# A change to a kernel

A Trainium2 kernel in Tile. Each change is traced through the code before it is run; then its result is given, and at the end why.

## The inputs

From the reference program:

~~~python
D_MODEL = 1024
BATCH = 1
SEQ = 512
DEPTH = 2
N_MIXERS = 2
N_CONV_LAYERS = (DEPTH + 1) // 2
N_MLA_LAYERS = DEPTH // 2
N_DENSE_LAYERS = (DEPTH + 1) // 2
N_MOE_LAYERS = DEPTH // 2
CONV_WIDTH = 3
N_HEADS = 8
QK_NOPE_DIM = 128
QK_ROPE_DIM = 64
QK_HEAD_DIM = QK_NOPE_DIM + QK_ROPE_DIM
V_HEAD_DIM = 128
Q_LORA_RANK = 384
KV_LORA_RANK = 256
ROPE_THETA = 10000.0
Q_BLOCK = 128
D_FF_DENSE = 2816
N_EXPERTS = 8
TOP_K = 2
D_FF_EXPERT = 2048
EPS = 1e-6
kernel_name = "hybrid_shortconv_mla_moe_trunk"
_drawn_inputs = setup_inputs
def setup_inputs(seed: int = 0) -> dict:
    key = jax.random.key(seed)
    ks = jax.random.split(key, 24)
    f32 = jnp.float32
    res_scale = (2 * DEPTH) ** -0.5
    def w(k, shape, fan_in, extra=1.0):
        return jax.random.normal(k, shape, f32) * (fan_in ** -0.5) * extra
    def gain(k, shape):
        return 1.0 + 0.02 * jax.random.normal(k, shape, f32)
    x = jax.random.normal(ks[0], (BATCH, SEQ, D_MODEL), f32)
    start = jax.random.randint(ks[1], (BATCH, 1), 0, 4096, dtype=jnp.int32)
    positions = (start + jnp.arange(SEQ, dtype=jnp.int32)[None, :]).astype(jnp.int32)
    return {
        "x": x,
        "positions": positions,
        "norm_mix": gain(ks[2], (DEPTH, D_MODEL)),
        "norm_ffn": gain(ks[3], (DEPTH, D_MODEL)),
        "conv_w_in": w(ks[4], (N_CONV_LAYERS, D_MODEL, 3 * D_MODEL), D_MODEL),
        "conv_w": w(ks[5], (N_CONV_LAYERS, CONV_WIDTH, D_MODEL), CONV_WIDTH),
        "conv_w_out": w(ks[6], (N_CONV_LAYERS, D_MODEL, D_MODEL), D_MODEL, res_scale),
        "mla_w_down": w(ks[7], (N_MLA_LAYERS, D_MODEL, Q_LORA_RANK + KV_LORA_RANK + QK_ROPE_DIM), D_MODEL),
        "mla_q_a_norm": gain(ks[8], (N_MLA_LAYERS, Q_LORA_RANK)),
        "mla_kv_a_norm": gain(ks[9], (N_MLA_LAYERS, KV_LORA_RANK)),
        "mla_w_uq": w(ks[10], (N_MLA_LAYERS, Q_LORA_RANK, N_HEADS * QK_HEAD_DIM), Q_LORA_RANK),
        "mla_w_ukv": w(ks[11], (N_MLA_LAYERS, KV_LORA_RANK, N_HEADS * (QK_NOPE_DIM + V_HEAD_DIM)), KV_LORA_RANK),
        "mla_q_norm": gain(ks[12], (N_MLA_LAYERS, QK_HEAD_DIM)),
        "mla_k_norm": gain(ks[13], (N_MLA_LAYERS, QK_HEAD_DIM)),
        "mla_w_o": w(ks[14], (N_MLA_LAYERS, N_HEADS * V_HEAD_DIM, D_MODEL), N_HEADS * V_HEAD_DIM, res_scale),
        "ffn_w_gate": w(ks[15], (N_DENSE_LAYERS, D_MODEL, D_FF_DENSE), D_MODEL),
        "ffn_w_up": w(ks[16], (N_DENSE_LAYERS, D_MODEL, D_FF_DENSE), D_MODEL),
        "ffn_w_down": w(ks[17], (N_DENSE_LAYERS, D_FF_DENSE, D_MODEL), D_FF_DENSE, res_scale),
        "moe_router": w(ks[18], (N_MOE_LAYERS, D_MODEL, N_EXPERTS), D_MODEL),
        "moe_w_gate": w(ks[19], (N_MOE_LAYERS, N_EXPERTS, D_MODEL, D_FF_EXPERT), D_MODEL),
        "moe_w_up": w(ks[20], (N_MOE_LAYERS, N_EXPERTS, D_MODEL, D_FF_EXPERT), D_MODEL),
        "moe_w_down": w(ks[21], (N_MOE_LAYERS, N_EXPERTS, D_FF_EXPERT, D_MODEL), D_FF_EXPERT, res_scale),
    }
def setup_inputs(seed=0):
    import zlib
    import numpy as np
    out = dict(_drawn_inputs(seed))
    spreads = {}
    factors = {'norm_ffn': 2.747,
     'mla_q_a_norm': 8.0,
     'mla_kv_a_norm': 7.525,
     'mla_q_norm': 8.0,
     'mla_k_norm': 8.0}
    for name, (base, spread) in spreads.items():
        noise = np.random.default_rng([zlib.crc32(name.encode()), seed]).standard_normal(out[name].shape)
        drawn = base * np.exp(spread * noise) if base else spread * noise
        out[name] = __import__('jax').numpy.asarray(drawn.astype(out[name].dtype))
    for name, factor in factors.items():
        out[name] = (out[name] * factor).astype(out[name].dtype)
    return out
~~~

## The kernel

This version passes the check below. Parts that the changes do not touch are left out, as marked.

~~~python
import math
from contextlib import ExitStack
from itertools import chain
import concourse.bass as bass
import concourse.tile as tile
from concourse import mybir
from concourse.bass import ds
from concourse._compat import with_exitstack
F32 = mybir.dt.float32
F32R = mybir.dt.float32r
BF16 = mybir.dt.bfloat16
I32 = mybir.dt.int32
AF = mybir.ActivationFunctionType
ALU = mybir.AluOpType
AX = mybir.AxisListType
PSUM = bass.MemoryType.PSUM
DRAM = bass.MemoryType.DRAM
P = 128
T = 512
D = 1024
NB = D // P
TB = T // P
EPS = 1e-6
H = 8
NE = 8
CAP = 152
HC = CAP // 2
ROWS = 640
NF = 16
CW = 2176
NFS = 4
TW = 16
V_MIX0, V_FFN0, V_MIX1, V_FFN1 = 0, 8, 16, 24
V_CONV = 32
V_QA = 56
V_KVA = 59
V_QN = 61
V_KN = 62
NV = 63
class Stream:
    def __init__(self, nc, raw_pool, pool, chunks, ahead, raws):
        self.nc, self.raw_pool, self.pool, self.chunks = nc, raw_pool, pool, chunks
        self.ahead, self.raws = ahead, raws
        self.limit = self.raw_limit = len(chunks)
        self.n_raw = self.n_split = self.n_lo = 0
        self.raw, self.hi, self.lo = {}, {}, {}
        self.k, self.j, self.manual = -1, TW, False
        self.raw_0 = self.raws2 = 0
    def load(self, parts=None):
        src, w, _ = self.chunks[self.n_raw]
        wt = CW if self.chunks[self.n_raw][2] is F32R else w
        slot = (self.n_raw - self.raw_0) % (self.raws + self.raws2)
        pool, n = (self.raw_pool, self.raws) if slot < self.raws else (self.raw_pool2, self.raws2)
        t = pool.tile([P, wt], F32, name="w_raw", tag="w_raw", bufs=n)
        self.raw[self.n_raw] = t
        self.n_raw += 1
        if parts is None:
            self.nc.sync.dma_start(t[:, :w], src)
            return
        a = 0
        for n in parts:
            self.nc.sync.dma_start(t[:, a:a + n], src[:, a:a + n])
            a += n
            yield
    def split_hi(self):
        k = self.n_split
        _, w, lo_dt = self.chunks[k]
        wt = CW if lo_dt is F32R else w
        hi = self.pool.tile([P, wt], F32R, name="w_hi", tag="w_hi", bufs=self.ahead + 1)
        self.nc.scalar.copy(hi[:, :w], self.raw[k][:, :w])
        self.hi[k] = hi
        self.n_split += 1
    def split_lo(self):
        k = self.n_lo
        _, w, lo_dt = self.chunks[k]
        wt = CW if lo_dt is F32R else w
        lo = self.pool.tile([P, wt], lo_dt, name="w_lo", tag="w_lo", bufs=self.ahead + 1)
        self.nc.vector.tensor_tensor(lo[:, :w], self.raw.pop(k)[:, :w], self.hi[k][:, :w].bitcast(F32), ALU.subtract)
        self.lo[k] = lo
        self.n_lo += 1
    def split(self, parts=None):
        if parts is None:
            self.split_hi()
            self.split_lo()
            return
        k = self.n_split
        raw = self.raw.pop(k)
        hi = self.hi[k] = self.pool.tile([P, CW], F32R, name="w_hi", tag="w_hi", bufs=self.ahead + 1)
        lo = self.lo[k] = self.pool.tile([P, CW], F32R, name="w_lo", tag="w_lo", bufs=self.ahead + 1)
        self.n_split += 1
        self.n_lo += 1
        a = 0
        for n in parts:
            s = slice(a, a + n)
            self.nc.scalar.copy(hi[:, s], raw[:, s])
            self.nc.vector.tensor_tensor(lo[:, s], raw[:, s], hi[:, s].bitcast(F32), ALU.subtract)
            a += n
            yield
    def chunk(self):
        self.k += 1
        if self.manual:
            return self.hi[self.k], self.lo[self.k]
        while self.n_split < min(self.k + self.ahead + 1, self.limit):
            while self.n_raw < min(self.n_split + self.raws, self.raw_limit):
                list(self.load())
            list(self.split())
        self.hi.pop(self.k - 1, None)
        self.lo.pop(self.k - 1, None)
        return self.hi[self.k], self.lo[self.k]
    def block(self):
        if self.j == TW:
            self.chunk()
            self.j = 0
        s = slice(self.j * P, (self.j + 1) * P)
        self.j += 1
        return self.hi[self.k][:, s], self.lo[self.k][:, s]
class Blocks:
    def __init__(self, tiles):
        self.tiles = tiles
    def __getitem__(self, idx):
        return self.tiles[idx[1] // 4][idx[0], idx[1] % 4, idx[2]]
@with_exitstack
def hybrid_trunk_kernel(ctx, tc, xT_in, pos_in, vecs_in, rope_g, invf_in, ident_in, cst_in, info_in, dslot_in, gain_in,
                        tab_init, w_a, w_hp, w_o, router_in, w_moe, out):
    nc = tc.nc
    mm = nc.tensor.matmul
    act = nc.scalar.activation
    tt = nc.vector.tensor_tensor
    ts = nc.vector.tensor_scalar
    stt = nc.vector.scalar_tensor_tensor
    cpool = ctx.enter_context(tc.tile_pool(name="cpool", bufs=1))
    spool = ctx.enter_context(tc.tile_pool(name="spool", bufs=2))
    dram = ctx.enter_context(tc.tile_pool(name="dram", bufs=1, space=DRAM))
    NA = 52
    chunks = [(w_a[i], 2048, F32R) for i in range(NA)]
    for n in ("h0", "h1", "h2", "o0", "h3", "o1", "o2", "o3"):
        i = int(n[1])
        chunks.append((w_hp[i], 2176, F32R) if n[0] == "h" else (w_o[i], 2048, F32R))
    assert len(chunks) == NA + 8
    n_dense = len(chunks)
    chunks += [(w_moe[i], 2048, BF16) for i in range(NE * 24)]
    xctx, wctx = ExitStack(), ExitStack()
    def right(c, name):
        return c.enter_context(tc.tile_pool(name=name, bufs=1, side="right"))
    xT = right(ctx, "xtpool").tile([P, NB, T], F32, name="xT")
    xpool = right(xctx, "xpool")
    ws = Stream(nc, right(wctx, "rpool"), right(wctx, "wpool"), chunks, 1, 2)
    ws.limit = n_dense
    ws.raw_limit = n_dense
    vec = cpool.tile([P, NV], F32, name="vec")
    parts = [384] * 5 + [128], [256, 384, 384, 1024]
    first = chain(ws.load(parts[0]), ws.load(parts[1]))
    for kb in range(NB):
        next(first)
        if kb == 0:
            nc.sync.dma_start(vec, vecs_in)
        if kb == 5:
            next(first)
        nc.sync.dma_start(xT[:, kb, :], xT_in[:, kb, :])
    list(first)
    ident = cpool.tile([P, P], F32, name="ident")
    ones = cpool.tile([P, P], F32, name="ones")
    nc.vector.memset(ones, 1.0)
    mhalf = cpool.tile([P, 16], F32, name="mhalf")
    nc.vector.memset(mhalf, -0.5)
    ones_b = cpool.tile([P, P], BF16, name="ones_b")
    nc.vector.memset(ones_b, 1.0)
    ident_b = cpool.tile([P, P], BF16, name="ident_b")
    tri = cpool.tile([P, P], BF16, name="tri")
    mask_b = cpool.tile([P, P], BF16, name="mask_b")
    info = cpool.tile([P, TB, 3 + 3 * NE], BF16, name="info")
    rest = cpool.tile([P, 76 + CAP], F32, name="rest")
    dslot = cpool.tile([HC, 2], F32, name="dslot")
    rhl = cpool.tile([P, NB, 2 * NE], F32R, name="rhl")
    def constants(pool):
        nc.sync.dma_start(ident, ident_in)
        tri_f = pool.tile([P, P], F32, name="trif", bufs=1)
        nc.gpsimd.dma_start(tri_f, cst_in[:, 0:P])
        mask_f = pool.tile([P, P], F32, name="maskf", bufs=1)
        nc.gpsimd.dma_start(mask_f, cst_in[:, P:2 * P])
        rt = pool.tile([P, NB, NE], F32, name="rt", bufs=1)
        nc.gpsimd.dma_start(rt, router_in)
        inf = pool.tile([P, TB, 3], F32, name="inf", bufs=1)
        nc.gpsimd.dma_start(inf, info_in)
        nc.gpsimd.dma_start(rest, cst_in[:, 2 * P:])
        nc.gpsimd.dma_start(dslot, dslot_in)
        nc.vector.tensor_copy(tri, tri_f)
        nc.vector.tensor_copy(mask_b, mask_f)
        nc.vector.tensor_copy(ident_b, ident)
        nc.vector.tensor_copy(info[:, :, 0:3], inf)
        tt(rt, rt, vec[:, V_FFN1:V_FFN1 + NB][:, :, None].to_broadcast([P, NB, NE]), ALU.mult)
        nc.scalar.copy(rhl[:, :, 0:NE], rt)
        tt(rhl[:, :, NE:], rt, rhl[:, :, 0:NE].bitcast(F32), ALU.subtract)
        zero = pool.tile([P, T], F32, name="zero", tag="t1")
        nc.vector.memset(zero, 0.0)
        for i in range(2):
            nc.gpsimd.dma_start(out[T:T + P, i * T:(i + 1) * T], zero)
            nc.gpsimd.dma_start(out[T + P:T + CAP, i * T:(i + 1) * T], zero[0:CAP - P])
    def rsqrt_s(out_t, m):
        n = 1
        for d in m.shape[1:]:
            n *= d
        h = mhalf[:, 0:n]
        if len(m.shape) == 3:
            h = h.rearrange("p (a b) -> p a b", a=m.shape[1])
        nc.gpsimd.tensor_tensor(out_t, m, h, ALU.pow)
    def col(i):
        return vec[:, i:i + 1]
    def block3(ps, kc, n, xh, xl):
        wh, wl = ws.block()
        mm(ps, wh, xh[:, kc, :], start=kc == 0, stop=False)
        mm(ps, wh, xl[:, kc, :], start=False, stop=False)
        mm(ps, wl, xh[:, kc, :], start=False, stop=kc == n - 1)
    def row3(ps, n, xh, xl):
        for kc in range(n):
            block3(ps, kc, n, xh, xl)
    def rsqrt(out_t, m, tmp):
        nc.scalar.sqrt(out_t, m)
        nc.vector.reciprocal(out_t, out_t)
        tt(tmp, out_t, out_t, ALU.mult)
        tt(tmp, tmp, m, ALU.mult)
        ts(tmp, tmp, -0.5, 1.5, op0=ALU.mult, op1=ALU.add)
        tt(out_t, out_t, tmp, ALU.mult)
    def quarter(part, i, dt=F32R):
        return xpool.tile([P, 4, T], dt, name=f"x{part}{i}", tag=f"x{part}{i}")
    def arena(part):
        return Blocks([quarter(part, i) for i in range(2)])
    def new_xs():
        return arena("h"), arena("l"), xpool.tile([P, T], F32, name="acc")
    def sumsq(acc, kb, src, pool):
        if kb == 0:
            act(acc, src, AF.Square)
        else:
            sq = pool.tile([P, T], F32, name="sq", tag="sq")
            act(sq, src, AF.Square)
            tt(acc, acc, sq, ALU.add)
    def split_x(xs, kb, g, pool):
        xh, xl, acc = xs
        act(xh[:, kb, :], xT[:, kb, :], AF.Copy, scale=col(g + kb))
        stt(xl[:, kb, :], xT[:, kb, :], col(g + kb), xh[:, kb, :].bitcast(F32), op0=ALU.mult, op1=ALU.subtract)
        sumsq(acc, kb, xT[:, kb, :], pool)
    def tok_sums(ps, acc):
        for tb in range(TB):
            mm(ps[:, tb:tb + 1], acc[:, tb * P:(tb + 1) * P], ones[:, 0:1], start=True, stop=True)
    rctx = ExitStack()
    rope_pool = rctx.enter_context(tc.tile_pool(name="rope", bufs=1))
    with tc.tile_pool(name="dn", bufs=1) as dn, tc.tile_pool(name="dt", bufs=2) as dt, \
            tc.tile_pool(name="dps", bufs=8, space=PSUM) as dps:
        def psum():
            return dps.tile([P, T], F32, name="ps", tag="ps")
        def norm_bcast(acc):
            ps = psum()
            mm(ps, ones, acc, start=True, stop=True)
            m = dt.tile([P, T], F32, name="t1")
            ts(m, ps, 1.0 / D, EPS, op0=ALU.mult, op1=ALU.add)
            r = dt.tile([P, T], F32, name="rb")
            rsqrt(r, m, dt.tile([P, T], F32, name="t2"))
            return r
        warm = dt.tile([P, T], BF16, name="warm", bufs=1)
        nc.vector.memset(warm, 0.0)
        ps = psum()
        for i in range(10):
            mm(ps, warm[:, 0:P], warm, start=i == 0, stop=i == 9)
        xs = new_xs()
        rows0 = [psum() for _ in range(3)]
        first = chain(ws.split(parts[0]), ws.split(parts[1]))
        for kb in range(NB):
            next(first)
            if kb == 5:
                next(first)
            split_x(xs, kb, V_MIX0, dt)
            for ps in rows0:
                block3(ps, kb, NB, xs[0], xs[1])
        list(first)
        assert ws.k == 1 and ws.j == 8
        gh = dn.tile([P, 11, T], F32R, name="ah")
        gl = dn.tile([P, 11, T], F32R, name="al")
        vpad = [dn.tile([P, T + 2], F32, name=f"vp{i}") for i in range(2)]
        for t in vpad:
            nc.vector.memset(t[:, 0:2], 0.0)
        for i in range(NB):
            pc, pu, pb = rows0 if i == 0 else [psum() for _ in range(3)]
            if i:
                row3(pc, NB, xs[0], xs[1])
                row3(pu, NB, xs[0], xs[1])
                row3(pb, NB, xs[0], xs[1])
            if i == 0:
                r = norm_bcast(xs[2])
                r2 = dn.tile([P, T], F32, name="r2")
                tt(r2, r, r, ALU.mult)
            c = dt.tile([P, T], F32, name="t1")
            tt(c, pc, r2, ALU.mult)
            vp = vpad[i % 2]
            tt(vp[:, 2:], pu, c, ALU.mult)
            y = dt.tile([P, T], F32, name="t2")
            act(y, vp[:, 0:T], AF.Copy, scale=col(V_CONV + i))
            stt(y, vp[:, 1:T + 1], col(V_CONV + 8 + i), y, op0=ALU.mult, op1=ALU.add)
            stt(y, vp[:, 2:T + 2], col(V_CONV + 16 + i), y, op0=ALU.mult, op1=ALU.add)
            b = dt.tile([P, T], F32, name="t1")
            tt(b, pb, r, ALU.mult)
            tt(y, y, b, ALU.mult)
            nc.scalar.copy(gh[:, i, :], y)
            tt(gl[:, i, :], y, gh[:, i, :].bitcast(F32), ALU.subtract)
            if i == 1:
                tables = rope_tables(tc, rope_pool, dt, pos_in, invf_in, rope_g)
                constants(dt)
        xs = new_xs()
        for fo in range(NB):
            ps = psum()
            row3(ps, NB, gh, gl)
            tt(xT[:, fo, :], ps, xT[:, fo, :], ALU.add)
            split_x(xs, fo, V_FFN0, dt)
        for half in range(2):
            ah = dn.tile([P, 11, T], F32R, name="ah")
            al = dn.tile([P, 11, T], F32R, name="al")
            for f in range(11):
                pg, pu = psum(), psum()
                row3(pg, NB, xs[0], xs[1])
                row3(pu, NB, xs[0], xs[1])
                if half == 0 and f == 0:
                    r = norm_bcast(xs[2])
                g = dt.tile([P, T], F32, name="t1")
                tt(g, pg, r, ALU.mult)
                act(g, g, AF.Silu)
                u = dt.tile([P, T], F32, name="t2")
# ... lines 326 to 331 left out
            for fo in range(NB):
# ... lines 333 to 335 left out
                if half == 1:
                    split_x(xs, fo, V_MIX1, dt)
    mctx = ExitStack()
    mp = mctx.enter_context(tc.tile_pool(name="mp", bufs=1))
    mps = mctx.enter_context(tc.tile_pool(name="mps", bufs=1, space=PSUM))
    def psum(tag="fs"):
        return mps.tile([P, T], F32, name=tag, tag=tag, bufs=NFS if tag == "fs" else 8 - NFS)
    def small(shape, name, bufs=2):
        return spool.tile([P] + shape, F32, name=name, tag=f"s_{name}", bufs=bufs)
    m1ctx = ExitStack()
    mt = m1ctx.enter_context(tc.tile_pool(name="m1", bufs=2))
    ch = mp.tile([P, 5, T], F32R, name="ch")
    cl = mp.tile([P, 5, T], F32R, name="cl")
    acc_q = mt.tile([P, T], F32, name="acc_q", bufs=1)
    acc_kv = mt.tile([P, T], F32, name="acc_kv", bufs=1)
    m = cpool.tile([P, 12], F32, name="m12")
    rs = cpool.tile([P, 12], F32, name="rs12")
    r1sq = cpool.tile([P, 4], F32, name="r1sq")
    r1, s_cq, s_ckv = rs[:, 0:4], rs[:, 4:8], rs[:, 8:12]
    def down_row(i):
        ps = psum("ps")
        row3(ps, NB, xs[0], xs[1])
        g = V_QA + i
        act(ch[:, i, :], ps, AF.Copy, scale=col(g))
        sumsq(acc_q if i < 3 else acc_kv, i if i < 3 else i - 3, ps, mt)
        stt(cl[:, i, :], ps, col(g), ch[:, i, :].bitcast(F32), op0=ALU.mult, op1=ALU.subtract)
# ... lines 362 to 377 left out
    kr_raw = mt.tile([P, T], F32, name="kr_raw")
# ... lines 379 to 381 left out
    kr_t = mt.tile([P, TB, 64], F32, name="kr_t")
# ... lines 383 to 388 left out
    ssr = cpool.tile([P, 4], F32, name="ssr")
    junk = mt.tile([P, 192], F32, name="junk", bufs=1)
# ... lines 391 to 393 left out
    def rope(dst, src, tb4, nh, which):
        t = [tables[:, which, i, :, None, :].to_broadcast([P, TB, nh, 32]) for i in range(4)]
        a = mt.tile([P, TB, nh, 32], F32, name="ra", tag="ra", bufs=1)
        b = mt.tile([P, TB, nh, 32], F32, name="rb2", tag="rb2", bufs=1)
# ... lines 398 to 401 left out
        a = mt.tile([P, TB, nh, 32], F32, name="ra", tag="ra", bufs=1)
        b = mt.tile([P, TB, nh, 32], F32, name="rb2", tag="rb2", bufs=1)
# ... lines 404 to 406 left out
    kr = mp.tile([P, TB, 1, 64], F32, name="kr")
    rope(kr, kr_t[:, :, None, :], TB, 1, 1)
    def bc(ap, shape):
        return ap[:, :, None].to_broadcast(shape)
    def split_ps(hi, lo, ps, g=None):
        if g is None:
            nc.scalar.copy(hi, ps)
            tt(lo, ps, hi.bitcast(F32), ALU.subtract)
        else:
            act(hi, ps, AF.Copy, scale=g)
            stt(lo, ps, g, hi.bitcast(F32), op0=ALU.mult, op1=ALU.subtract)
# ... lines 418 to 420 left out
    sc2 = cpool.tile([P, 8], F32, name="sc2")
    tt(sc2, rs[:, 4:12], rs[:, 4:12], ALU.mult)
    m1ctx.close()
    mt = mctx.enter_context(tc.tile_pool(name="mt", bufs=2))
    o_ar = [quarter(part, 0) for part in "hl"]
    qk_ar = [quarter(part, 1) for part in "hl"]
    b8 = [P, TB, 2]
    class Pair:
        def __init__(s, hp):
            s.hp = hp
            s.n_h, s.n_o = (0, 1, 2, 4)[hp], (3, 5, 6, 7)[hp]
            s.o = [t[:, 2 * (hp % 2):2 * (hp % 2) + 2, :] for t in o_ar]
            s.qr = [t[:, hp % 2, :] for t in qk_ar]
            s.kr = [t[:, 2 + hp % 2, :] for t in qk_ar]
            s.qT, s.kT, s.pt = {}, {}, {}
        def begin(s):
            s.w = ws.hi[NA + s.n_h], ws.lo[NA + s.n_h]
            s.q_sb = mp.tile([P, TB, 2, 192], F32, name="q_sb")
            s.k_sb = mp.tile([P, TB, 2, P], F32, name="k_sb")
            s.v = [mt.tile([P, TB, 2, P], F32R, name=n) for n in ("vh", "vl")]
            s.ssq, s.ssk = small([TB, 2], "ssq"), small([TB, 2], "ssk")
        def proj_kv(s, tb, tag):
# ... lines 443 to 445 left out
            for kc in range(2):
                w_s = slice(1152 + kc * 512, 1152 + (kc + 1) * 512)
                mm(ps, ch[:, 3 + kc, t_s], wh[:, w_s], start=kc == 0, stop=False)
                mm(ps, ch[:, 3 + kc, t_s], wl[:, w_s], start=False, stop=False)
                mm(ps, cl[:, 3 + kc, t_s], wh[:, w_s], start=False, stop=kc == 1)
            pv = ps.rearrange("p (h k d) -> p h k d", h=2, k=2)
            nc.scalar.copy(s.k_sb[:, tb], pv[:, :, 0, :])
            for h in range(2):
                junk = mt.tile([P, 192], F32, name="junk", bufs=1)
                act(junk[:, 0:P], pv[:, h, 0, :], AF.Square, accum_out=s.ssk[:, tb, h:h + 1])
            split_ps(s.v[0][:, tb], s.v[1][:, tb], pv[:, :, 1, :], s_ckv[:, tb:tb + 1])
        def proj_q(s, tb, tag):
# ... lines 458 to 460 left out
            for kc in range(3):
                w_s = slice(kc * 384, (kc + 1) * 384)
                mm(ps[:, 0:384], ch[:, kc, t_s], wh[:, w_s], start=kc == 0, stop=False)
                mm(ps[:, 0:384], ch[:, kc, t_s], wl[:, w_s], start=False, stop=False)
                mm(ps[:, 0:384], cl[:, kc, t_s], wh[:, w_s], start=False, stop=kc == 2)
            nc.scalar.copy(s.q_sb[:, tb], ps[:, 0:384].rearrange("p (h d) -> p h d", h=2))
            for h in range(2):
                junk = mt.tile([P, 192], F32, name="junk", bufs=1)
                act(junk, ps[:, h * 192:(h + 1) * 192], AF.Square, accum_out=s.ssq[:, tb, h:h + 1])
        def k_scales(s):
# ... lines 471 to 478 left out
            s.krh = mp.tile([P, TB, 2, 64], F32, name="krh")
            for h in range(2):
                nc.gpsimd.tensor_tensor(s.krh[:, :, h, :], kr[:, :, 0, :],
                                        s_k[:, :, h:h + 1].to_broadcast([P, TB, 64]), ALU.mult)
            for h in range(2):
                nc.gpsimd.tensor_tensor(s.k_sb[:, :, h, :], s.k_sb[:, :, h, :],
                                        a_k[:, :, h:h + 1].to_broadcast([P, TB, P]), ALU.mult)
        def q_scales(s):
            s_q = small([TB, 2], "s_q")
            ssq = s.ssq
            s.qro = mp.tile([P, TB, 2, 64], F32, name="qro")
            rope(s.qro, s.q_sb[:, :, :, 128:192], TB, 2, 0)
            tt(ssq, ssq, bc(sc2[:, 0:4], b8), ALU.mult)
            ts(ssq, ssq, 1.0 / 192, EPS, op0=ALU.mult, op1=ALU.add)
            rsqrt_s(s_q, ssq)
            tt(s_q, s_q, bc(s_cq, b8), ALU.mult)
            ts(s_q, s_q, 192.0 ** -0.5, None, op0=ALU.mult)
            s.s_q = s_q
        def prepare(s, tag="fs"):
# ... lines 498 to 505 left out
            for h in range(2):
                s.qT[h] = [mt.tile([P, T], F32R, name=n) for n in ("qTh", "qTl")]
                s.kT[h] = [mt.tile([P, T], F32R, name=n) for n in ("kTh", "kTl")]
# ... lines 509 to 512 left out
        def transposed(s, dst, src, g):
            ps = psum()
            for tb in range(TB):
                nc.tensor.transpose(ps[:, tb * P:(tb + 1) * P], src(tb), ident)
            split_ps(dst[0], dst[1], ps, g)
        def scores(s, h, qb):
            if qb == 0:
                s.pt = [mp.tile([P, TB, T], F32R, name=n) for n in ("pth", "ptl")]
# ... lines 521 to 525 left out
            for a, b in ((0, 0), (0, 1), (1, 0)):
                mm(ps[:, 0:n], s.qT[h][a][:, q_s], s.kT[h][b][:, 0:n], start=i == 0, stop=False)
                i += 1
            for a, b in ((0, 0), (0, 1), (1, 0)):
                mm(ps[:, 0:n], s.qr[a][rp, q_s], s.kr[b][rp, 0:n], start=False, stop=False)
            mm(ps[:, q_s], ident_b, mask_b, start=False, stop=True)
            mx = small([1], "mx", 4)
            nc.vector.tensor_reduce(mx, ps[:, 0:n], axis=AX.X, op=ALU.max)
            sq_ap = s.s_q[:, qb, h:h + 1]
            ts(mx, mx, sq_ap, -1.0, op0=ALU.mult, op1=ALU.mult)
            p = mt.tile([P, T], F32, name="p", bufs=3)
# ... lines 537 to 542 left out
        def probs(s, h, qb, p):
            n = (qb + 1) * P
            q_s = slice(qb * P, n)
            pt = psum("ps")
            for kb in range(qb + 1):
                nc.tensor.transpose(pt[:, kb * P:(kb + 1) * P], p[:, kb * P:(kb + 1) * P], ident)
            split_ps(s.pt[0][:, 0:qb + 1, q_s], s.pt[1][:, 0:qb + 1, q_s],
                     pt[:, 0:n].rearrange("p (k q) -> p k q", q=P))
        def values(s, h):
            ps = psum("ps")
            vh, vl = s.v
            for kb in range(TB):
                k_s = slice(kb * P, T)
                mm(ps[:, k_s], vh[:, kb, h, :], s.pt[0][:, kb, k_s], start=kb == 0, stop=False)
                mm(ps[:, k_s], vh[:, kb, h, :], s.pt[1][:, kb, k_s], start=False, stop=False)
                mm(ps[:, k_s], vl[:, kb, h, :], s.pt[0][:, kb, k_s], start=False, stop=kb == TB - 1)
            split_ps(s.o[0][:, h, :], s.o[1][:, h, :], ps)
        def head_mm(s, ps, fo, h, first=True, last=True):
            b_s = slice((2 * fo + h) * P, (2 * fo + h + 1) * P)
            mm(ps, s.wo[0][:, b_s], s.o[0][:, h, :], start=first, stop=False)
            mm(ps, s.wo[0][:, b_s], s.o[1][:, h, :], start=False, stop=False)
            mm(ps, s.wo[1][:, b_s], s.o[0][:, h, :], start=False, stop=last)
        def out_rows(s, heads):
            s.wo = ws.hi[NA + s.n_o], ws.lo[NA + s.n_o]
            for fo in range(NB):
                ps = psum()
                for h in heads:
                    s.head_mm(ps, fo, h, h == heads[0], h == heads[-1])
                tt(xT[:, fo, :], ps, xT[:, fo, :], ALU.add)
        def attend(s, h):
            p = {}
            for qb in range(TB + 1):
                if qb < TB:
                    p[qb] = s.scores(h, qb)
                if qb:
                    s.probs(h, qb - 1, p[qb - 1])
            s.values(h)
    def next_chunk():
        if ws.n_raw < ws.raw_limit:
            list(ws.load())
        list(ws.split())
# ... lines 584 to 597 left out
    acc = xpool.tile([P, T], F32, name="acc")
    mctx.close()
    rctx.close()
    mraw = ctx.enter_context(tc.tile_pool(name="mraw", bufs=1, reuse_waits="tile"))
    wmoe = ctx.enter_context(tc.tile_pool(name="wmoe", bufs=1, reuse_waits="tile"))
    fp = ctx.enter_context(tc.tile_pool(name="fp", bufs=2, reuse_waits="tile"))
    octx, pctx = ExitStack(), ExitStack()
    ot = octx.enter_context(tc.tile_pool(name="ot", bufs=2, reuse_waits="tile"))
    ips = ctx.enter_context(tc.tile_pool(name="ips", bufs=1, space=PSUM, reuse_waits="tile"))
    lps = pctx.enter_context(tc.tile_pool(name="lps", bufs=1, space=PSUM, reuse_waits="tile"))
    ops = pctx.enter_context(tc.tile_pool(name="ops", bufs=5, space=PSUM, reuse_waits="tile"))
    plt = lps.tile([P, T], F32, name="plt")
    misc = lps.tile([P, T], F32, name="misc")
# ... lines 611 to 613 left out
    ws.k, ws.raw_pool, ws.raws, ws.raw_limit = n_dense - 1, mraw, 5, len(chunks)
    ws.raw_0, ws.raws2 = n_dense, 1
    for _ in range(5):
        list(ws.load())
    man = ExitStack()
    man.enter_context(tc.manual_schedule())
    split = {}
    def logits(fo):
        xh, xl = split.pop(fo)
        mm(plt[0:2 * NE, :], rhl[:, fo, :], xh, start=fo == 0, stop=False)
        mm(plt[0:NE, :], rhl[:, fo, 0:NE], xl, start=False, stop=fo == NB - 1)
    for fo in range(NB):
        ps = ops.tile([P, T], F32, name="ps", tag="ps")
# ... lines 627 to 630 left out
        xh = ot.tile([P, T], F32R, name="xhr", bufs=3)
        xl = ot.tile([P, T], F32R, name="xlr", bufs=3)
# ... lines 633 to 637 left out
        sq = acc if fo == 0 else ot.tile([P, T], F32, name="sq", tag="sq")
        act(sq, xT[:, fo, :], AF.Square)
        if 0 < fo < NB - 1:
            nc.gpsimd.tensor_tensor(acc, acc, sq, ALU.add)
    tt(xl, xT[:, NB - 1, :], xh.bitcast(F32), ALU.subtract)
    tr = [[None, quarter(part, 1)] for part in "hl"]
    hps = []
    def rows_mm(i):
        hf, tb = divmod(i, TB)
        ps = ops.tile([P, T], F32, name="ps", tag="ps")
        hps.append(ps)
        for j in range(4):
            nc.tensor.transpose(ps[:, j * P:(j + 1) * P], xT[:, hf * 4 + j, tb * P:(tb + 1) * P], ident)
    def rows_ev(i):
        hf, tb = divmod(i, TB)
        hi, lo = tr[0][hf][:, tb, :], tr[1][hf][:, tb, :]
        act(hi, hps[i], AF.Copy, scale=r3[:, tb:tb + 1])
        stt(lo, hps[i], r3[:, tb:tb + 1], hi.bitcast(F32), op0=ALU.mult, op1=ALU.subtract)
# ... lines 656 to 660 left out
    lgt = ot.tile([2 * NE, T], F32, name="lgt", bufs=1)
# ... lines 662 to 666 left out
    for tb in range(TB):
        t_s = slice(tb * P, (tb + 1) * P)
        mm(pss[:, tb:tb + 1], acc[:, t_s], ones[:, 0:1], start=tb == 0, stop=tb == TB - 1)
    octx.close()
    wctx.close()
    gctx = ExitStack()
    gpool = right(gctx, "gpool")
    gain = gpool.tile([P, D], F32, name="gain")
    nc.gpsimd.dma_start(gain, gain_in)
    class Expert:
        def __init__(s, block_row, slot):
            s.block_row, s.slot = block_row, slot
        def select(s, e, eng):
            s.oh = fp.tile([P, TB, CAP], BF16, name="oh", bufs=1)
            for tb in range(TB):
                eng.tensor_scalar(s.oh[:, tb, :], iota, pos[:, tb, e:e + 1], None, op0=ALU.is_equal)
        def find(s, e):
            ps = ips.tile([P, 2, 2, 4], F32, name="ip")
            for k, c in enumerate((0, 3 + 3 * e)):
                for hf in range(2):
                    for tb in range(TB):
                        mm(ps[0:HC, k, hf, 0:3], s.oh[:, tb, hf * HC:(hf + 1) * HC], info[:, tb, c:c + 3],
                           start=tb == 0 and hf == 0 and k == 0, stop=tb == TB - 1 and hf == 1 and k == 1)
            s.place(ps[0:HC])
        def place(s, pv):
            idf = fp.tile([HC, 2, 2], F32, name="idf", bufs=2)
            s.ids = fp.tile([HC, 2, 2], I32, name="ids", bufs=2)
            nc.vector.tensor_reduce(idf[:, :, 0], pv[:, 0, :, 0:2], axis=AX.X, op=ALU.add)
            tt(idf[:, :, 1], pv[:, 0, :, 2], dslot, ALU.mult)
            tt(idf[:, :, 1], idf[:, :, 0], idf[:, :, 1], ALU.subtract)
            tt(idf[:, :, 1], idf[:, :, 1], dslot, ALU.add)
            nc.vector.tensor_copy(s.ids, idf)
            s.src = lambda hf: s.ids[:, hf, 0:1]
            s.dst = lambda hf: s.ids[:, hf, 1:2]
            s.gate = fp.tile([HC, 2], F32, name="gate", bufs=3)
            nc.vector.tensor_reduce(s.gate, pv[:, 1, :, 0:3], axis=AX.X, op=ALU.add)
            s.gate_ap = lambda hf: s.gate[:, hf:hf + 1]
        def gather(s):
            s.xr = late[0].tile([HC, 2, D], F32, name="xr")
            for hf in range(2):
                nc.gpsimd.indirect_dma_start(
                    out=s.xr[:, hf, :], out_offset=None, in_=hrow,
                    in_offset=bass.IndirectOffsetOnAxis(ap=s.src(hf), axis=0))
        def hold(s):
            s.xe, s.xb = xe2[:, :, s.slot], xb2[:, :, s.slot]
        def load_mm(s, g):
            if g == 0:
                s.hold()
            f0, f1 = ((0, 3), (3, 6), (6, 8))[g]
            ps = tps.tile([P, T], F32, name="tp", tag="tp")
            s.pv = ps[:, 0:(f1 - f0) * CAP].rearrange("p (f s) -> p f s", s=CAP)
            for f in range(f0, f1):
                for hf in range(2):
                    nc.tensor.transpose(s.pv[:, f - f0, hf * HC:(hf + 1) * HC],
                                        s.xr[:, hf, f * P:(f + 1) * P], ident[0:HC, 0:HC])
        def load_ev(s, g):
            f0, f1 = ((0, 3), (3, 6), (6, 8))[g]
            nc.scalar.copy(s.xe[:, f0:f1, 0, :], s.pv)
            nc.scalar.copy(s.xb[:, f0:f1, :], s.pv)
            tt(s.xe[:, f0:f1, 1, :], s.pv, s.xe[:, f0:f1, 0, :].bitcast(F32), ALU.subtract)
        def row(s, ps, hl, n, x2, xb, flip, late=()):
            order = [k for k in range(n) if k not in late]
            for kcs in (order, list(late)):
                for part in ((1, 0) if flip else (0, 1)):
                    for i, p in enumerate(ps):
                        for kc in kcs:
                            first = kc == order[0] and part == (1 if flip else 0)
                            final = kc == (late or order)[-1] and part == (0 if flip else 1)
                            if part == 0:
                                mm(p[:, 0:2 * CAP], hl[i][kc][0], x2[:, kc, :, :], start=first, stop=final)
                            else:
                                mm(p[:, 0:CAP], hl[i][kc][1], xb[:, kc, :], start=first, stop=final)
        def hidden_mm(s, f, flip):
            if f == 0:
                s.ae = ep2.tile([P, NF, 2, CAP], F32R, name="ae", bufs=1)
                s.ab = ep2.tile([P, NF, CAP], BF16, name="ab", bufs=1)
            s.ps = gps.tile([P, 2, T], F32, name="gu", tag="gu")
            b = s.block_row(2 * NB)
            s.row([s.ps[:, 0], s.ps[:, 1]], [b[0:NB], b[NB:]], NB, s.xe, s.xb, flip)
        def hidden_add(s):
            s.p2 = ep2.tile([P, 2, CAP], F32, name="p2")
            nc.scalar.copy(s.p2, s.ps[:, :, CAP:2 * CAP])
            tt(s.p2, s.ps[:, :, 0:CAP], s.p2, ALU.add)
        def hidden_gate(s):
            s.sg = ep2.tile([P, CAP], F32, name="sg")
            act(s.sg, s.p2[:, 0], AF.Silu)
            tt(s.sg, s.sg, s.p2[:, 1], ALU.mult)
        def hidden_split(s, f):
            nc.scalar.copy(s.ae[:, f, 0, :], s.sg)
            tt(s.ae[:, f, 1, :], s.sg, s.ae[:, f, 0, :].bitcast(F32), ALU.subtract)
            nc.scalar.copy(s.ab[:, f, :], s.sg)
        def down_mm(s, fo, flip):
            if fo == 0:
                s.y = late[0].tile([P, NB, CAP], F32, name="y")
            if fo % 2 == 0:
                s.ps = gps.tile([P, 2, T], F32, name="gu", tag="gu")
            s.row([s.ps[:, fo % 2]], [s.block_row(NF)], NF, s.ae, s.ab, flip, (NF - 1,) if fo == 0 else ())
        def down_add(s, fo):
            p2 = ep2.tile([P, 2, CAP], F32, name="p2")
            nc.scalar.copy(p2, s.ps[:, :, CAP:2 * CAP])
            tt(s.y[:, fo - 1:fo + 1, :], s.ps[:, :, 0:CAP], p2, ALU.add)
        def store_mm(s, g):
            if g == 0:
                s.yt = late[0].tile([HC, 2, D], F32, name="yt", bufs=1)
            hf, q = divmod(g, 2)
            s.tp = tps.tile([P, T], F32, name="tp", tag="tp")
            for i in range(4):
                nc.tensor.transpose(s.tp[0:HC, i * P:(i + 1) * P], s.y[:, q * 4 + i, hf * HC:(hf + 1) * HC], ident)
        def store_ev(s, g):
            hf, q = divmod(g, 2)
            act(s.yt[:, hf, q * T:(q + 1) * T], s.tp[0:HC, :], AF.Copy, scale=s.gate_ap(hf))
            if q == 1:
                nc.gpsimd.indirect_dma_start(
                    out=out, out_offset=bass.IndirectOffsetOnAxis(ap=s.dst(hf), axis=0),
                    in_=s.yt[:, hf, :], in_offset=None, compute_op=ALU.add)
    late = []
    def static_row(n):
        return [ws.block() for _ in range(n)]
    ws.raw_pool2 = ctx.enter_context(tc.tile_pool(name="mraw2", bufs=1, reuse_waits="tile"))
    list(ws.load())
    ep = ctx.enter_context(tc.tile_pool(name="ep", bufs=2, reuse_waits="tile"))
    octx = ExitStack()
    ot = octx.enter_context(tc.tile_pool(name="ot2", bufs=1, reuse_waits="tile"))
    hrow = dram.tile([T, D], F32, name="hrow")
    ebase, lower, tokf = rest[:, 0:8], rest[:, 8:72], rest[:, 72:76]
    iota = rest[:, 76:76 + CAP]
    sh3 = [P, TB, NE]
    sh4 = [P, TB, NE, NE]
    def ot1(shape, name, dt=F32):
        return ot.tile(shape, dt, name=name, tag=name)
    for part in range(2):
        tr[part][0] = quarter("hl"[part], 0)
    ws.pool = wmoe
    ws.ahead, ws.limit, ws.manual = 2, len(chunks), True
    ws.split_hi()
    ws.split_hi()
    sel = ot1([P, TB + 1, NE], "sel", BF16)
    nc.gpsimd.memset(sel[:, TB, :], 0.0)
    sel_b = sel[:, 0:TB, :]
    m4 = small([TB], "m4")
# ... lines 807 to 820 left out
    rank = cpool.tile(sh3, F32, name="rank")
    nc.vector.tensor_reduce(rank, cmp, axis=AX.X, op=ALU.add)
    ts(sel_b, rank, 2.0, None, op0=ALU.is_lt)
    mm(pc, tri, sel, start=True, stop=False)
    for tb in range(TB):
        mm(pc[:, tb + 1:, :], ones_b, sel[:, tb:tb + 1, :].to_broadcast([P, TB - tb, NE]), start=False, stop=tb == TB - 1)
    mx = ot1([P, TB], "mx4")
    nc.vector.tensor_reduce(mx, lg, axis=AX.X, op=ALU.max)
    pos = cpool.tile(sh3, F32, name="pos")
    stt(pos, pc[:, 0:TB, :], 1.0, sel_b, op0=ALU.add, op1=ALU.mult)
    cnt = cpool.tile([P, NE], F32, name="cnt")
# ... lines 832 to 834 left out
    for tb in range(TB):
        for e, eng in enumerate((nc.vector, nc.gpsimd)):
            eng.tensor_scalar(oh2[:, tb, e], iota, pos[:, tb, e:e + 1], None, op0=ALU.is_equal)
    ex[0].select(0, nc.gpsimd)
    xe2 = ep.tile([P, NB, 2, 2, CAP], F32R, name="xe", bufs=1)
    xb2 = ep.tile([P, NB, 2, CAP], BF16, name="xb", bufs=1)
# ... lines 841 to 846 left out
    for f in range(NB):
        ps = ops.tile([P, T], F32, name="ps", tag="ps")
        pv = ps[:, 0:2 * CAP].rearrange("p (e s) -> p e s", e=2)
        for part in range(2):
            for tb in range(TB):
                mm(pv, tr[part][f // 4][:, tb, (f % 4) * P:(f % 4 + 1) * P], oh2[:, tb],
                   start=part == 0 and tb == 0, stop=part == 1 and tb == TB - 1)
        g = col(V_FFN1 + f)
        act(xe2[:, f, :, 0, :], pv, AF.Copy, scale=g)
# ... lines 856 to 864 left out
    gts = cpool.tile(sh3, F32, name="gts")
# ... lines 866 to 875 left out
    tt(gv[:, :, :, 2], gl, gv[:, :, :, 1], ALU.subtract)
    octx.close()
    pctx.close()
    ep2 = ctx.enter_context(tc.tile_pool(name="ep2", bufs=2, reuse_waits="tile"))
    gps = ctx.enter_context(tc.tile_pool(name="gps", bufs=2, space=PSUM, reuse_waits="tile"))
    tps = ctx.enter_context(tc.tile_pool(name="tps", bufs=3, space=PSUM, reuse_waits="tile"))
    base = {}
    def base_mm(g):
        tb, hf = divmod(g, 2)
        base[g] = tps.tile([P, T], F32, name="tp", tag="tp")
        for i in range(4):
            nc.tensor.transpose(base[g][:, i * P:(i + 1) * P], xT[:, hf * 4 + i, tb * P:(tb + 1) * P], ident)
    def base_ev(g):
        tb, hf = divmod(g, 2)
        hs = ep2.tile([P, T], F32, name="hs", bufs=2)
        nc.scalar.copy(hs, base[g])
        nc.sync.dma_start(out[tb * P:(tb + 1) * P, hf * T:(hf + 1) * T], hs)
    def hrow_piece(tb):
        hs = gpool.tile([P, D], F32, name="hs")
        for hf in range(2):
            h = hs[:, hf * T:(hf + 1) * T]
            hi, lo = [t[hf][:, tb, :].bitcast(F32) for t in tr]
            nc.gpsimd.tensor_tensor(h, hi, lo, ALU.add)
            nc.gpsimd.tensor_tensor(h, h, gain[:, hf * T:(hf + 1) * T], ALU.mult)
        nc.gpsimd.dma_start(hrow[tb * P:(tb + 1) * P, :], hs)
    last_k = len(chunks) - 1
    for e in range(NE):
        x, nxt, prv = ex[e], ex[e + 1] if e + 1 < NE else None, ex[e - 1] if e else None
        for c in range(24):
            k = 24 * e + c
            storing = prv and 1 <= c <= 4
            loading = nxt and e > 0 and c in (17, 19, 21)
            based = e == 0 and c >= NF
            if storing:
                prv.store_mm(c - 1)
# ... lines 911 to 940 left out
            if e == 0:
                if c == 2:
                    x.find(0)
                    nxt.select(1, nc.gpsimd)
                if c in (2, 4, 6, 8):
                    hrow_piece(c // 2 - 1)
                if c == 9:
                    nxt.find(1)
                if c == 12:
                    gctx.close()
                    xctx.close()
                    late.append(right(ctx, "late"))
            elif nxt and c == 3:
                nxt.select(e + 1, nc.gpsimd)
            elif nxt and c == 6:
                nxt.find(e + 1)
                nxt.gather()
    extra = cpool.tile([P, NE + 1], I32, name="extra")
    nx = ep2.tile([P, NE + 1], F32, name="nx", bufs=1)
    nx2 = ep2.tile([P, NE], F32, name="nx2", bufs=1)
# ... lines 961 to 968 left out
    nc.scalar.copy(extra, nx)
    man.close()
    tab = dram.tile([NE * ROWS, 16], I32, name="tab")
    any_extra = nc.values_load(extra[0:1, NE:NE + 1], min_val=0, max_val=3)
    with tc.For_i(0, any_extra, 3):
        nc.gpsimd.dma_start(tab, tab_init)
        pay = ep.tile([P, TB, 16], I32, name="pay", bufs=1)
        nc.vector.memset(pay, 0)
# ... lines 977 to 979 left out
        slot = ep.tile(sh3, F32, name="slot", bufs=1)
        tt(slot, pos, ebase[:, None, :].to_broadcast(sh3), ALU.add)
        idxf = ep.tile([P, TB, 2], F32, name="idxf", bufs=1)
        for k in range(2):
            w = ep.tile(sh3, F32, name="selk", bufs=1)
            stt(w, rank, float(k), slot, op0=ALU.is_equal, op1=ALU.mult)
            nc.vector.tensor_reduce(idxf[:, :, k], w, axis=AX.X, op=ALU.add)
        idx = ep.tile([P, TB, 2], I32, name="idx", bufs=1)
        nc.vector.tensor_copy(idx, idxf)
        for tb in range(TB):
            for k in range(2):
                nc.gpsimd.indirect_dma_start(
                    out=tab, out_offset=bass.IndirectOffsetOnAxis(ap=idx[:, tb, k:k + 1], axis=0),
                    in_=pay[:, tb, :], in_offset=None)
        with tc.For_i(0, NE, 1) as e:
            n_chunk = nc.values_load(extra[0:1, ds(e, 1)], min_val=0, max_val=3)
            with tc.For_i(0, n_chunk, 1) as i:
                tx = ep.tile([HC, 2, 16], I32, name="tx", bufs=1)
                gx = ep.tile([HC, 2], I32, name="gx", bufs=1)
                for hf in range(2):
                    r0 = ds(e * ROWS + i * CAP + (CAP + hf * HC), HC)
                    nc.sync.dma_start(tx[:, hf, :], tab[r0])
                    nc.sync.dma_start(gx[:, hf:hf + 1], tab[r0, ds(e + 2, 1)])
                wx = Stream(nc, mraw, wmoe, [(w_moe[ds(e * 24 + c, 1)].rearrange("o p w -> (o p) w"), 2048, BF16)
                                             for c in range(24)], 2, 5)
                x = Expert(lambda n: [wx.block() for _ in range(n)], 0)
                x.src, x.dst = (lambda hf: tx[:, hf, 0:1]), (lambda hf: tx[:, hf, 1:2])
                x.gate_ap = lambda hf: gx[:, hf:hf + 1].bitcast(F32)
                x.gather()
                for g in range(3):
                    x.load_mm(g)
                    x.load_ev(g)
                for f in range(NF):
                    x.hidden_mm(f, 0)
                    x.hidden_add()
                    x.hidden_gate()
                    x.hidden_split(f)
                for fo in range(NB):
                    x.down_mm(fo, 0)
                    if fo % 2:
                        x.down_add(fo)
                for g in range(4):
                    x.store_mm(g)
                    x.store_ev(g)
def rope_tables(tc, cpool, mt, pos_in, invf_in, rope_g):
    nc = tc.nc
    act = nc.scalar.activation
    tt = nc.vector.tensor_tensor
    ts = nc.vector.tensor_scalar
    stt = nc.vector.scalar_tensor_tensor
    rg = cpool.tile([P, 128], F32, name="rg")
    nc.gpsimd.dma_start(rg, rope_g)
    posi = cpool.tile([P, TB], I32, name="posi")
    nc.gpsimd.dma_start(posi, pos_in)
    invf = cpool.tile([P, 32], F32, name="invf")
    nc.gpsimd.dma_start(invf, invf_in)
    posf = cpool.tile([P, TB], F32, name="posf")
    nc.vector.tensor_copy(posf, posi)
    sh = [P, TB, 32]
    ang = mt.tile(sh, F32, name="ang")
    k = mt.tile(sh, F32, name="angk")
    tt(ang, posf[:, :, None].to_broadcast(sh), invf[:, None, :].to_broadcast(sh), ALU.mult)
    magic = 1.5 * 2.0 ** 23
    ts(k, ang, 1.0 / (2.0 * math.pi), magic, op0=ALU.mult, op1=ALU.add)
    ts(k, k, -magic, None, op0=ALU.add)
    rest = 2.0 * math.pi
    for i in range(6):
        q = 2.0 ** (-3 - 6 * i)
        piece = math.floor(rest / q) * q if i < 5 else rest
        rest -= piece
        stt(ang, k, -piece, ang, op0=ALU.mult, op1=ALU.add)
    lim = 3.1415925
    ts(ang, ang, lim, -lim, op0=ALU.min, op1=ALU.max)
    sin = mt.tile(sh, F32, name="sin")
    cos = mt.tile(sh, F32, name="cos")
    act(sin, ang, AF.Sin)
    act(cos, ang, AF.Sin, scale=0.5)
    tt(cos, cos, cos, ALU.mult)
    ts(cos, cos, -2.0, 1.0, op0=ALU.mult, op1=ALU.add)
    tab = cpool.tile([P, 2, 4, TB, 32], F32, name="ropetab")
    for w in range(2):
        g1 = rg[:, w * 64:w * 64 + 32][:, None, :].to_broadcast(sh)
        g2 = rg[:, w * 64 + 32:w * 64 + 64][:, None, :].to_broadcast(sh)
        tt(tab[:, w, 0], cos, g1, ALU.mult)
        tt(tab[:, w, 1], sin, g2, ALU.mult)
        tt(tab[:, w, 2], cos, g2, ALU.mult)
        tt(tab[:, w, 3], sin, g1, ALU.mult)
    return tab
def _host(inp):
    import numpy as np
    a = {k: np.asarray(v) for k, v in inp.items()}
    f = np.float32
    def fm(v):
        return np.ascontiguousarray(v.reshape(-1, P).T)
    def blocks(w):
        k, n = w.shape
        return w.reshape(k // P, P, n // P, P).transpose(2, 0, 1, 3)
    def pack(b):
        b = b.reshape(-1, TW, P, P)
        return b.transpose(0, 2, 1, 3).reshape(-1, P, TW * P)
    x = a["x"][0]
    xT = np.ascontiguousarray(x.T.reshape(NB, P, T).transpose(1, 0, 2))
    pos = np.ascontiguousarray(a["positions"].reshape(TB, P).T)
    qn, kn = a["mla_q_norm"][0], a["mla_k_norm"][0]
    vecs = np.concatenate([fm(a["norm_mix"][0]), fm(a["norm_ffn"][0]), fm(a["norm_mix"][1]), fm(a["norm_ffn"][1]),
                           fm(a["conv_w"][0][0]), fm(a["conv_w"][0][1]), fm(a["conv_w"][0][2]),
                           fm(a["mla_q_a_norm"][0]), fm(a["mla_kv_a_norm"][0]), fm(qn[:128]), fm(kn[:128])], 1)
    assert vecs.shape == (P, NV)
    rope_g = np.ascontiguousarray(np.broadcast_to(np.concatenate([qn[128:], kn[128:]])[None], (P, 128)))
    invf = np.ascontiguousarray(np.broadcast_to(
        (10000.0 ** (-np.arange(0, 64, 2) / 64.0)).astype(f)[None], (P, 32)))
    ident = np.eye(P, dtype=f)
# ... lines 1092 to 1126 left out
    gain = np.ascontiguousarray(np.broadcast_to(a["norm_ffn"][1][None], (P, D)))
    dslot = np.ascontiguousarray((T + np.arange(CAP)).astype(f).reshape(2, HC).T)
    cst = np.ascontiguousarray(np.concatenate([tri, causal, ebase, lower, tok, iota], 1))
    tab = np.zeros((NE * ROWS, 16), np.int32)
    tab[:, 1] = T + np.arange(NE * ROWS) % CAP
    return dict(xT_in=xT, pos_in=pos, vecs_in=vecs, rope_g=rope_g, invf_in=invf, ident_in=ident, cst_in=cst, info_in=info, dslot_in=dslot, gain_in=gain,
                tab_init=tab, w_a=w_a, w_hp=w_hp, w_o=w_o, router_in=router, w_moe=w_moe)
def kernel(**inputs):
    import concourse.bacc as _bacc
    import concourse.tile as _tile
    import numpy as _np
    from concourse.bass_utils import run_bass_kernel_spmd as _run
    nc = _bacc.Bacc("TRN2", target_bir_lowering=False, num_devices=1)
    arrays, args = {}, {}
    for name, a in _host(inputs).items():
        a = _np.ascontiguousarray(a)
        arrays[name] = a
        args[name] = nc.dram_tensor(name, a.shape, mybir.dt.from_np(a.dtype), kind="ExternalInput").ap()
    args["out"] = nc.dram_tensor("out", (T + CAP, D), F32, kind="ExternalOutput").ap()
# ... lines 1146 to 1150 left out
~~~

## The check

Each version is built for the chip and then run in the instruction-level simulator with its race detector on. The run must end, and the outputs must be finite and agree with the reference within bounds. A version can fail by a data race, a semaphore race, a deadlock, NaN or inf, wrong values, a read of memory that it has not written, or a refusal by the build. The simulator fills memory that was never written with NaN and refuses most reads of bytes that still belong to an earlier tile. Tile gives a tile its slot at its first write; tiles of one tag take their slots in the order in which the code first writes them, while other ready work may be reordered; a deadlock over slots is found when the kernel is built.

## Change 1, to the kernel above

~~~diff
--- before.py
+++ after.py
@@ -175,15 +175,15 @@
     def constants(pool):
         nc.sync.dma_start(ident, ident_in)
         tri_f = pool.tile([P, P], F32, name="trif", bufs=1)
-        nc.gpsimd.dma_start(tri_f, cst_in[:, 0:P])
+        nc.sync.dma_start(tri_f, cst_in[:, 0:P])
         mask_f = pool.tile([P, P], F32, name="maskf", bufs=1)
-        nc.gpsimd.dma_start(mask_f, cst_in[:, P:2 * P])
+        nc.sync.dma_start(mask_f, cst_in[:, P:2 * P])
         rt = pool.tile([P, NB, NE], F32, name="rt", bufs=1)
-        nc.gpsimd.dma_start(rt, router_in)
+        nc.sync.dma_start(rt, router_in)
         inf = pool.tile([P, TB, 3], F32, name="inf", bufs=1)
-        nc.gpsimd.dma_start(inf, info_in)
-        nc.gpsimd.dma_start(rest, cst_in[:, 2 * P:])
-        nc.gpsimd.dma_start(dslot, dslot_in)
+        nc.sync.dma_start(inf, info_in)
+        nc.sync.dma_start(rest, cst_in[:, 2 * P:])
+        nc.sync.dma_start(dslot, dslot_in)
         nc.vector.tensor_copy(tri, tri_f)
         nc.vector.tensor_copy(mask_b, mask_f)
         nc.vector.tensor_copy(ident_b, ident)
@@ -194,8 +194,8 @@
         zero = pool.tile([P, T], F32, name="zero", tag="t1")
         nc.vector.memset(zero, 0.0)
         for i in range(2):
-            nc.gpsimd.dma_start(out[T:T + P, i * T:(i + 1) * T], zero)
-            nc.gpsimd.dma_start(out[T + P:T + CAP, i * T:(i + 1) * T], zero[0:CAP - P])
+            nc.sync.dma_start(out[T:T + P, i * T:(i + 1) * T], zero)
+            nc.sync.dma_start(out[T + P:T + CAP, i * T:(i + 1) * T], zero[0:CAP - P])
     def rsqrt_s(out_t, m):
         n = 1
         for d in m.shape[1:]:
@@ -256,6 +256,8 @@
             r = dt.tile([P, T], F32, name="rb")
             rsqrt(r, m, dt.tile([P, T], F32, name="t2"))
             return r
+        man = ExitStack()
+        man.enter_context(tc.manual_schedule())
         warm = dt.tile([P, T], BF16, name="warm", bufs=1)
         nc.vector.memset(warm, 0.0)
         ps = psum()
@@ -272,7 +274,7 @@
             for ps in rows0:
                 block3(ps, kb, NB, xs[0], xs[1])
         list(first)
-        assert ws.k == 1 and ws.j == 8
+        man.close()
         gh = dn.tile([P, 11, T], F32R, name="ah")
         gl = dn.tile([P, 11, T], F32R, name="al")
         vpad = [dn.tile([P, T + 2], F32, name=f"vp{i}") for i in range(2)]
@@ -1028,11 +1030,11 @@
     ts = nc.vector.tensor_scalar
     stt = nc.vector.scalar_tensor_tensor
     rg = cpool.tile([P, 128], F32, name="rg")
-    nc.gpsimd.dma_start(rg, rope_g)
+    nc.sync.dma_start(rg, rope_g)
     posi = cpool.tile([P, TB], I32, name="posi")
-    nc.gpsimd.dma_start(posi, pos_in)
+    nc.sync.dma_start(posi, pos_in)
     invf = cpool.tile([P, 32], F32, name="invf")
-    nc.gpsimd.dma_start(invf, invf_in)
+    nc.sync.dma_start(invf, invf_in)
     posf = cpool.tile([P, TB], F32, name="posf")
     nc.vector.tensor_copy(posf, posi)
     sh = [P, TB, 32]
~~~

### Trace

1. The hunks, in order:
   - `constants`: the loads of `tri_f`, `mask_f`, `rt`, `inf`, `rest` and `dslot` move from `nc.gpsimd` to `nc.sync`.
   - `constants`, end: the four zero stores into `out[T:T + CAP]` move to `nc.sync`.
   - Before `warm`: `man.enter_context(tc.manual_schedule())` opens. It covers the warm matmuls, `new_xs`, `rows0` (three `ps` banks of eight), the splits of `first`, `split_x` and `block3`. Tags touched are `w_raw`, `w_hi`, `w_lo`, `ps` and `sq`.
   - After `list(first)`: the assert is dropped and `man.close()` takes its place.
   - `rope_tables`: the loads of `rg`, `posi` and `invf` move to `nc.sync`.

2. Are the moved loads legal on the sync queue? Each copies F32 to F32, or I32 to I32 (`posi`). None casts, accumulates or uses an indirect offset. The Trainium skill's DMA page ties casts and accumulation to the GpSimd queue, and plain copies may be issued from SP. Shapes are unchanged, and the readers (`tensor_copy(tri, tri_f)`, `tensor_copy(posf, posi)`) take their waits from Tile. Legal.

3. Do the zero stores still precede the later accumulates into `out`? The scatter in `store_ev` writes `out` from gpsimd with `compute_op=ALU.add`, now behind stores from another queue. Both name `out` as a tensor, so the dependence is one that Tile tracks, with a semaphore across engines. `zero` keeps tag `t1`, and its `memset` comes before the stores. This closes.

4. Does dropping the assert alter any state? Eight trips of three `ws.block()` calls give 24 blocks. `j` starts at `TW`=16, so `chunk()` runs at blocks 0 and 16, leaving `k`=1 and `j`=8. The assert held and emitted nothing.

5. Now the manual region. Before it, `first` loaded chunks 0 and 1, so `n_raw`=2. The stream has `ahead`=1 and `raws`=2, so `w_raw`, `w_hi` and `w_lo` have two slots each. `ws.manual` is still False; it is set True only near `ws.pool = wmoe`. Inside the region the order on each engine is the code's order, so reordering of ready work no longer helps.

6. Trip kb=0. `next(first)` enters `split(parts[0])` with `k`=0: `hi[0]` and `lo[0]` are allocated, `n_split`=1, and columns 0:384 are split. After `split_x`, the first `block()` calls `chunk()`: `self.k`=0, and `n_split`=1 is below `min(0+1+1, 60)`=2.
   - Inner loop: `n_raw`=2 < `min(1+2, 60)`=3, so chunk 2 is loaded into a `w_raw` tile. Both slots are held by raw 0 and raw 1, so this load takes raw 0's slot.
   - `list(self.split())` then splits chunk 1 whole: `hi[1]`, `lo[1]`, `n_split`=`n_lo`=2.

   Both `w_hi` slots are now taken, by chunks 0 and 1.

7. Does the load of chunk 2 stall anything by itself? Raw 0 is still read by the splits of kb=1 to 5, traced later than this load. On the sync queue the DMA must wait for those reads, which are scalar and vector work. If only per-engine order counts, nothing else on sync inside the region is needed by them, so this load alone does not close a cycle.

8. Trips kb=1 to 4 each split a further 384 columns of chunk 0. Columns 0:1920 are done after kb=4, which covers blocks 0 to 14.

9. Trip kb=5. The first `next(first)` splits the last 128 columns, 1920:2048, which is block 15. The second `next(first)` ends the first generator and enters `split(parts[1])`. There `k = self.n_split` is 2, not 1, since step 6 already split chunk 1. So it pops raw 2 and makes `hi[2]` and `lo[2]` under `w_hi` and `w_lo`, and issues `nc.scalar.copy(hi[:, s], raw[:, s])` for 256 columns, followed by the vector subtract into `lo[2]`.

10. Which slot can `hi[2]` take? With two slots held by `hi[0]` and `hi[1]`, it needs `hi[0]` released, meaning after its last reader. Block index is 3*kb + i, so block 15 is the first `block3` of kb=5 and is still in chunk 0 (`j`=15). Its matmuls `mm(ps, wh, xh[:, kc, :], ...)` read `hi[0]` and `xh[:, 5, :]`, and they are traced after the copy into `hi[2]`.

11. Who writes `xh[:, 5, :]`? `split_x(xs, 5, V_MIX0, dt)`, by `act(xh[:, kb, :], xT[:, kb, :], AF.Copy, ...)` on ScalarE. The code calls it after both `next(first)` lines, so on the scalar queue it stands behind the copy into `hi[2]`. The Trainium skill's PSUM page gives ScalarE and VectorE as strict FIFO. The cycle is:
    - the copy into `hi[2]` waits for block 15's matmuls to release `hi[0]`;
    - those matmuls wait for `xh[:, 5, :]`;
    - that activation waits behind the copy on ScalarE.

    VectorE holds the twin: the subtract into `lo[2]` waits for `lo[0]`, whose last reader `mm(ps, wl, xh[:, kc, :])` needs the same activation, while the `stt` making `xl[:, 5, :]` stands behind the subtract.

12. Could the version before the change have run the same trace? Yes: without the manual region, the ready `split_x` of kb=5 may be placed ahead of the blocked copy, block 15 runs, and `hi[0]` frees. The manual order removes exactly that freedom. No other slot can serve, since `hi[1]` is read from block 16 onwards, later still.

13. Remaining places. The warm group ends with `stop=i == 9` in its own `ps` tile, and `rows0` takes three more of the eight banks. The `sq` tile rotates over two buffers; square and add for one kb are adjacent in order, so it causes no stall. `man` is rebound later to a fresh `ExitStack`, after this one is closed.

14. Weighing: the moved DMAs and the dropped assert look harmless. The manual region fixes an order in which the split of chunk 2 needs a slot whose last reader depends on work queued behind that split. This holds on every schedule that keeps code order, and no data is reached before it. The forecast is a deadlock over the `w_hi`/`w_lo` slots, most likely reported while building.

Verdict before the run: it deadlocks (chance of passing: 4 in 100).

### Result

The version deadlocked.

~~~text
DeadlockException: Deadlock detected!
Tile w_hi_235 (needed by I-237, InstTensorCopy from kernel.py::95) is waiting for a slot of tag 'w_hi' (without tag= or offset=, a tile's tag is its name) of pool 'wpool' (bufs=2); all of that tag's slots are held by w_hi_147, w_hi_156.
Tile w_raw_349 (needed by I-350, InstDMACopy from kernel.py::58) is waiting for a slot of tag 'w_raw' (without tag= or offset=, a tile's tag is its name) of pool 'rpool' (bufs=2); all of that tag's slots are held by w_raw_154, w_raw_347.
If the tiles on a line above must be live at the same time, raise bufs= for their tag or give some of them another tag.
  line 1148, in kernel: with _tile.TileContext(nc) as tc:
~~~

## Trying a fix

Steps 6, 9 and 11 found it: `w_hi_235` is `hi[2]`; `w_hi_147` and `w_hi_156` are chunks 0 and 1. The `w_raw_349` line queues behind it. A repair must stop `chunk()` splitting chunk 1, so that `parts[1]` splits chunk 1 at kb=5.

~~~diff
--- before.py
+++ after.py
@@ -266,4 +266,5 @@
         xs = new_xs()
         rows0 = [psum() for _ in range(3)]
+        ws.manual = True
         first = chain(ws.split(parts[0]), ws.split(parts[1]))
         for kb in range(NB):
@@ -275,4 +276,5 @@
                 block3(ps, kb, NB, xs[0], xs[1])
         list(first)
+        ws.manual = False
         man.close()
         gh = dn.tile([P, 11, T], F32R, name="ah")
~~~

With `ws.manual` set, the region creates only `hi[0]` and `hi[1]`, which fit two slots. At kb=5 the 256 split columns cover blocks 16 and 17, and the 384 at kb=6 and kb=7 cover three blocks each. Afterwards `n_raw` and `n_split` are 2; `chunk()` at `k`=2 brings them to 5 and 4, as before. The remaining risk is some other wait that the fixed order hid, which seems small. Chance of passing: 88 in 100.

The patched version passed the check.

The run confirms that no deadlock over slots is left and the values hold; the patched version was not run on a chip. The patch cures the fault and keeps the manual region and the moved DMAs. It gives up loading chunk 2 inside the region. "A repair must stop `chunk()` splitting chunk 1" is too strong: from the code, `split_x` placed before both `next(first)` lines would also break the ring. No run tested that.

## Why change 1 failed

Under a fixed order, an instruction that needs a slot may not stand ahead, in its engine's queue, of work on which that slot's last use depends, when no other slot of the tag can serve. The rule follows from in-order queues and a slot given at first write. That `tc.manual_schedule()` keeps code order is inferred from the code, and both runs fit it. Before the change, the scheduler was free to place `split_x` ahead of the blocked copy.

On a chip. The build stops while the instructions are being ordered, so no program exists and nothing reaches a chip.

The trace in hindsight. Steps 9 to 11 decided it: k is 2, both slots are held, and the activation stands behind the copy. The recount agrees: 5*384+128=2048 columns, 16 blocks, block 15 in kb=5.

Step 6 says the chunk 2 load "takes raw 0's slot". Raw 1's last reads are in the whole split at kb=0, before raw 0's at kb=5, so raw 1's slot frees first and is the likely one. Step 7 carries that over in "the DMA must wait for those reads". Neither affects the ring. Step 1's list of tags is incomplete: the region also makes `warm`, `acc` and the quarters `xh0`, `xh1`, `xl0` and `xl1`, none of whose slots is waited for in the ring.

Steps 5 and 12 rested on a guess about what manual scheduling fixes; the runs fit it. The `w_raw` wait, which the trace did not foresee, is a consequence. The patched version keeps the moved DMAs and the dropped assert and passes, as step 14 expected of them.

To carry over. When a region is put under a fixed instruction order, run the allocation counters by hand through it, and check that neither the last uses of the tile that holds each new tile's slot, nor anything on which they depend, directly or through other engines, stands behind the instruction that waits for that slot. A helper that prefetches on its own inside the region, as `chunk()` does, needs the same count.
